# A change to a kernel

A Trainium2 kernel in Tile. Each change is traced through the code before it is run; then its result is given, and at the end why.

## The inputs

From the reference program:

~~~python
D_MODEL = 1024
BATCH = 1
SEQ = 1024
DEPTH = 2
HEAD_DIM = 64
D_MIX = D_MODEL
ATTN_WIDTH = D_MIX // 2
ATTN_Q_HEADS = ATTN_WIDTH // HEAD_DIM
ATTN_KV_HEADS = ATTN_Q_HEADS // 4
ATTN_GROUP = ATTN_Q_HEADS // ATTN_KV_HEADS
KV_WIDTH = ATTN_KV_HEADS * HEAD_DIM
WINDOW = 128
BLOCK = 128
ROPE_THETA = 500000.0
ROT_DIM = HEAD_DIM // 4
GM_WIDTH = D_MIX // 4
GM_HEADS = GM_WIDTH // HEAD_DIM
CHUNK = 128
CONV_CH = D_MIX - ATTN_WIDTH - GM_WIDTH
CONV_WIDTH = 31
CONV_PAD = CONV_WIDTH // 2
D_FF = ((8 * D_MODEL // 3 + 255) // 256) * 256
PLE_DIM = 256
EPS = 1e-6
NEG_INF = -1e30
Q_OFF = 0
K_OFF = Q_OFF + ATTN_WIDTH
V_OFF = K_OFF + KV_WIDTH
GM_OFF = V_OFF + KV_WIDTH
CONV_OFF = GM_OFF + 2 * GM_WIDTH
IN_COLS = CONV_OFF + 2 * CONV_CH
kernel_name = "hymba_style_hybrid_encoder_block"
_first_inputs = setup_inputs
_narrow_inputs = setup_inputs
~~~

The reference program's inputs, by name, type and shape:

~~~text
x: float32 [1, 1024, 1024]
p: float32 [2, 1, 1024, 256]
positions: int32 [1, 1024]
norm_mix_g: float32 [2, 1024]
w_in: float32 [2, 1024, 1792]
q_norm_g: float32 [2, 64]
k_norm_g: float32 [2, 64]
sink: float32 [2, 8]
gm_ln_g: float32 [2, 256]
gm_ln_b: float32 [2, 256]
gm_ws: float32 [2, 4, 128, 128]
gm_bs: float32 [2, 4, 128]
conv_w: float32 [2, 31, 256]
conv_b: float32 [2, 256]
conv_ln_g: float32 [2, 256]
conv_ln_b: float32 [2, 256]
out_norm_g: float32 [2, 1024]
w_out: float32 [2, 1024, 1024]
norm_ffn_g: float32 [2, 1024]
w_gate_up: float32 [2, 1024, 5632]
w_down: float32 [2, 2816, 1024]
ple_norm_g: float32 [2, 1024]
w_ple_gate: float32 [2, 1024, 1024]
w_ple_proj: float32 [2, 256, 1024]
~~~

## The kernel

This version passes the check below. Parts that the changes do not touch are left out, as marked.

~~~python
from contextlib import ExitStack
import concourse.bass as bass
import concourse.tile as tile
from concourse import mybir
from concourse.masks import make_identity
from concourse._compat import with_exitstack
F32 = mybir.dt.float32
F32R = mybir.dt.float32r
I32 = mybir.dt.int32
AF = mybir.ActivationFunctionType
ALU = mybir.AluOpType
AX = mybir.AxisListType
P = 128
S = 1024
D = 1024
NB = S // P
DEPTH = 2
NK = D // P
HD = 64
DFF = 2816
NF = DFF // P
CONV_W = 31
CONV_PAD = 15
PLE = 256
EPS = 1e-6
NEG = -1e30
K_OFF = 512
GU_OFF = 768
GV_OFF = 1024
CA_OFF = 1280
CG_OFF = 1536
INV_FREQ = (1.0, 0.1939227432012558, 0.03760603070259094, 0.007292664609849453,
            0.0014142135623842478, 0.00027424818836152554,
            5.3182957344688475e-05, 1.0313385246263351e-05)
TWO_PI_PARTS = (6.28125, 0.0019350051879882812, 3.019813448190689e-07, 1.0253376273028358e-11)
TWO_PI_ORDER = ((0, 0), (1, 0), (0, 1), (2, 0), (1, 1), (0, 2), (2, 1), (1, 2), (0, 3), (2, 2))
INV_2PI = 0.15915494309189535
MAGIC = 12582912.0
N_U = 37
N_T = 6
FG = 2
PLE_LAG = 1
N_AHEAD = 4
AHEAD = ((0, 1), (2,))
BEHIND = ((3,),)
CONV_RATE = 1.0
GM_RATE = 0.8
KV_RATE = 1.0
Q_RATE = 0.5
ATT_RATE = 1.5
ATT_EARLY = 0.3
HALF = (slice(0, 512), slice(512, 1024))
@with_exitstack
def tile_encoder_trunk(ctx: ExitStack, tc: tile.TileContext, x, p, positions, norm_mix_g, w_in,
                       q_norm_g, k_norm_g, sink, gm_ln_g, gm_ln_b, gm_ws, gm_bs, conv_w, conv_b,
                       conv_ln_g, conv_ln_b, out_norm_g, w_out, norm_ffn_g, w_gate_up, w_down,
                       ple_norm_g, w_ple_gate, w_ple_proj, out):
    nc = tc.nc
    cp = ctx.enter_context(tc.tile_pool(name="cp", bufs=1))
    sp = ctx.enter_context(tc.tile_pool(name="sp", bufs=6))
    up = ctx.enter_context(tc.tile_pool(name="up", bufs=N_U))
    tp = ctx.enter_context(tc.tile_pool(name="tp", bufs=N_T))
    wp = ctx.enter_context(tc.tile_pool(name="wp", bufs=3))
    ps_a = ctx.enter_context(tc.tile_pool(name="ps_a", bufs=3, space=bass.MemoryType.PSUM))
    ps_t = ctx.enter_context(tc.tile_pool(name="ps_t", bufs=4, space=bass.MemoryType.PSUM))
    ps_o = ctx.enter_context(tc.tile_pool(name="ps_o", bufs=1, space=bass.MemoryType.PSUM))
    dp = ctx.enter_context(tc.tile_pool(name="dp", bufs=1, space=bass.MemoryType.DRAM))
    uid = [0]
    def nm(s):
        uid[0] += 1
        return f"{s}_{uid[0]}"
    def U(name, dt=F32):
        return up.tile([P, 1024], dt, tag="u", name=nm(name))
    def T(name, dt=F32):
        return tp.tile([P, 512], dt, tag="tmp", name=nm(name))
    def BA():
        return ps_a.tile([P, 512], F32, tag="a", name=nm("pa"))
    def BO():
        return ps_o.tile([P, 512], F32, tag="o", name=nm("po"))
    def BT():
        return ps_t.tile([P, 512], F32, tag="t", name=nm("pt"))
    turn = [0]
    def BU():
        turn[0] = (turn[0] + 1) % 7
        return BT() if turn[0] % 2 else BA()
    def small(n, name="sm"):
        return sp.tile([P, n], F32, tag=f"s{n}", name=nm(name), bufs=32 if n == 4 else None)
    def f(ap):
        return ap.bitcast(F32)
    def copy_h(dst, src, scale=1.0):
        nc.scalar.activation(dst, src, AF.Copy, scale=scale)
    def sub_l(dst, src, h):
        nc.vector.tensor_tensor(out=dst, in0=src, in1=f(h), op=ALU.subtract)
    def scaled_l(dst, src, col, h):
        nc.vector.scalar_tensor_tensor(out=dst, in0=src, scalar=col, in1=f(h), op0=ALU.mult,
                                       op1=ALU.subtract)
    class Back:
        def __init__(self):
            self.jobs = []
        def add(self, gen, rate):
            self.jobs.append([gen, rate, 0.0])
            return gen
        def rate(self, gen, rate):
            for j in self.jobs:
                if j[0] is gen:
                    j[1] = rate
        def tick(self):
            for j in list(self.jobs):
                j[2] += j[1]
                while j[2] >= 1.0:
                    j[2] -= 1.0
                    if next(j[0], self) is self:
                        self.jobs.remove(j)
                        break
        def until(self, gen, cond):
            while not cond() and any(j[0] is gen for j in self.jobs):
                if next(gen, self) is self:
                    self.jobs[:] = [j for j in self.jobs if j[0] is not gen]
        def drain(self, gen=None):
            for j in list(self.jobs):
                if gen is None or j[0] is gen:
                    for _ in j[0]:
                        pass
                    self.jobs.remove(j)
    bg = Back()
    xin = []
    def x_load(c):
        raws = []
        for hb in range(2):
            raw = U("xin").rearrange("p (b m) -> p b m", b=4)
            nc.sync.dma_start(
                out=raw, in_=x[0, hb * 512:(hb + 1) * 512, c * 256:(c + 1) * 256]
                .rearrange("(b q) m -> q b m", q=P))
            raws.append(raw)
        xin.append(raws)
    rows0 = U("rows0")
    nc.scalar.dma_start(out=rows0[0:16, 0:P], in_=norm_mix_g.rearrange("l (k c) -> (l k) c", c=P))
    x_load(0)
    ident = cp.tile([P, P], F32, name="ident")
    make_identity(nc, ident)
    col_of = {"mix": (0, NK)}
    cols0 = cp.tile([P, 16], F32, name="cols0")
    pst = BT()
    nc.tensor.transpose(pst[:, 0:16], rows0[0:16, 0:P], ident[0:16, 0:16])
    nc.vector.tensor_copy(out=cols0, in_=pst[:, 0:16])
    def col(nme, layer, k):
        b, n = col_of[nme]
        c = b + layer * n + k
        return (cols0 if nme == "mix" else cols1)[:, c:c + 1]
    xd = dp.tile([NK, P, S], F32, name="xd")
    def load_w(src, shape, eng=None, heng=None):
        raw = wp.tile([P, 1024], F32, tag="raw", name=nm("raw"))
        h = wp.tile([P, 1024], F32R, tag="wh", name=nm("wh"))
        l = wp.tile([P, 1024], F32R, tag="wl", name=nm("wl"))
        a, b = shape
        nc.sync.dma_start(out=raw.rearrange("p (a b) -> p a b", a=a), in_=src)
        if heng is None:
            copy_h(h, raw)
        else:
            heng.tensor_copy(out=h, in_=raw)
        (eng or nc.vector).tensor_tensor(out=l, in0=raw, in1=f(h), op=ALU.subtract)
        return (h.rearrange("p (a b) -> p a b", a=a), l.rearrange("p (a b) -> p a b", a=a))
    def rows_of(w, r, n, c, m):
        return w[r:r + n * P, c:c + m].rearrange("(k q) m -> q k m", q=P)
    def step_mm(b, w, hl, first, last):
        wh, wl = w
        nc.tensor.matmul(b, lhsT=wh, rhs=hl[:, 0:512], start=first, stop=False)
        nc.tensor.matmul(b, lhsT=wh, rhs=hl[:, 512:1024], start=False, stop=False)
        nc.tensor.matmul(b, lhsT=wl, rhs=hl[:, 0:512], start=False, stop=last)
    def half_mm(bank, pairs, evac):
        b, n = bank(), len(pairs)
        for i, (w, hl) in enumerate(pairs):
            step_mm(b, w, hl, i == 0, i == n - 1)
            if i % 2 == 1:
                bg.tick()
        evac(b)
    class Norm:
        def __init__(self):
            self.hl = []
            st = U("st")
            self.s, self.bc = st[:, 0:512], st[:, 512:1024]
    def norm_add(n, X, nme, layer):
        m = len(n.hl)
        g = col(nme, layer, m)
        hl = U("hl", F32R)
        copy_h(hl[:, 0:512], X, g)
        scaled_l(hl[:, 512:1024], X, g, hl[:, 0:512])
        n.hl.append(hl)
        add_square(n, X, m)
    def add_square(n, X, m, eng=None):
        if m == 0:
            nc.scalar.activation(n.s, X, AF.Square)
        else:
            sq = T("sq")
            nc.scalar.activation(sq, X, AF.Square)
            (eng or nc.gpsimd).tensor_tensor(out=n.s, in0=n.s, in1=sq, op=ALU.add)
    def rsqrt_cols(dst, src, scale):
        t = small(dst.shape[-1], "ms")
        nc.vector.tensor_scalar(out=t, in0=src, scalar1=scale, scalar2=EPS, op0=ALU.mult,
                                op1=ALU.add)
        nc.gpsimd.tensor_tensor(out=dst, in0=t, in1=mhalf[:, 0:dst.shape[-1]], op=ALU.pow)
    def bcast_rows(r):
        ps = BT()
        for j in range(4):
            nc.tensor.transpose(ps[:, j * P:(j + 1) * P], r[:, j:j + 1].to_broadcast([P, P]),
                                ident)
        return ps
    def norm_end(n):
        ps = BO()
        for b in range(4):
            nc.tensor.matmul(ps[:, b:b + 1], lhsT=n.s[:, b * P:(b + 1) * P], rhs=ones, start=True,
                             stop=True)
        n.r = small(4, "rcol")
        rsqrt_cols(n.r, ps[:, 0:4], 1.0 / D)
        nc.scalar.copy(n.bc, bcast_rows(n.r))
    nrm = [Norm(), Norm()]
    w_first = [load_w(rows_of(w_in[0], 0, NK, c0, P), (NK, P)) for c0 in (CG_OFF, CA_OFF)]
    for c in range(1, 4):
        x_load(c)
    ones = cp.tile([P, 1], F32, name="ones")
    nc.vector.memset(ones, 1.0)
    par = cp.tile([P, 2], F32, name="par")
    nc.gpsimd.memset(par, 0.0)
    nc.gpsimd.memset(par[0:HD, 0:1], 1.0)
    nc.gpsimd.memset(par[HD:P, 1:2], 1.0)
    mhalf = cp.tile([P, 32], F32, name="mhalf")
    nc.vector.memset(mhalf, -0.5)
    mask = cp.tile([P, 384], F32, name="mask")
    nc.gpsimd.memset(mask, 0.0)
    nc.gpsimd.affine_select(out=mask, in_=mask, pattern=[[1, 384]], compare_op=ALU.is_ge,
                            fill=NEG, base=0, channel_multiplier=-1)
    nc.gpsimd.affine_select(out=mask, in_=mask, pattern=[[-1, 384]], compare_op=ALU.is_ge,
                            fill=NEG, base=256, channel_multiplier=1)
    rows1 = U("rows1")
    rows2 = U("rows2")
    r0 = 0
    for nme, src in (("ffn", norm_ffn_g), ("ple", ple_norm_g),
                     ("out", out_norm_g), ("cb", conv_b), ("clg", conv_ln_g),
                     ("clb", conv_ln_b)):
        n = DEPTH * src.shape[1] // P
        nc.gpsimd.dma_start(out=rows1[r0:r0 + n, 0:P],
                            in_=src.rearrange("l (k c) -> (l k) c", c=P))
        col_of[nme] = (r0, n // DEPTH)
        r0 += n
    nc.gpsimd.dma_start(out=rows1[r0:r0 + 8, 0:P], in_=gm_bs.rearrange("l h c -> (l h) c"))
    col_of["gbs"] = (r0, 4)
    r0 += 8
    n1 = r0
    nc.gpsimd.dma_start(out=rows2[0:124, 0:P],
                        in_=conv_w.rearrange("l t (c q) -> (l t c) q", q=P))
    cols1 = cp.tile([P, n1], F32, name="cols1")
    cols2 = cp.tile([P, 124], F32, name="cols2")
    qkg = cp.tile([P, DEPTH, 2, HD], F32, name="qkg")
    nsink = cp.tile([P, DEPTH, 8], F32, name="nsink")
    psink = cp.tile([P, DEPTH, 8], F32, name="psink")
    cosf = cp.tile([P, NB, 2, 8], F32, name="cosf")
    sinf = cp.tile([P, NB, 2, 8], F32, name="sinf")
    for i in range(DEPTH):
        nc.gpsimd.dma_start(out=qkg[:, i, 0, :], in_=q_norm_g[i:i + 1, :].to_broadcast([P, HD]))
        nc.gpsimd.dma_start(out=qkg[:, i, 1, :], in_=k_norm_g[i:i + 1, :].to_broadcast([P, HD]))
        nc.gpsimd.dma_start(out=psink[:, i, :], in_=sink[i:i + 1, :].to_broadcast([P, 8]))
    posi = U("posi", I32)[0:8, 0:P]
    nc.gpsimd.dma_start(out=posi, in_=positions.rearrange("o (b q) -> (o b) q", q=P))
    def setup_gen():
        pst = BO()
        nc.tensor.transpose(pst[:, 0:n1], rows1[0:n1, 0:P], ident[0:n1, 0:n1])
        nc.tensor.transpose(pst[:, 128:252], rows2[0:124, 0:P], ident[0:124, 0:124])
        nc.vector.tensor_copy(out=cols1, in_=pst[:, 0:n1])
        nc.vector.tensor_copy(out=cols2, in_=pst[:, 128:252])
        yield
        nc.vector.tensor_scalar(out=qkg[:, :, 0, :], in0=qkg[:, :, 0, :], scalar1=HD ** -0.5,
                                scalar2=None, op0=ALU.mult)
        nc.vector.tensor_scalar(out=nsink, in0=psink, scalar1=-1.0, scalar2=None, op0=ALU.mult)
        posf = U("posf")[0:8, 0:P]
        nc.vector.tensor_copy(out=posf, in_=posi)
        pst = BO()
        nc.tensor.transpose(pst[:, 0:8], posf, ident[0:8, 0:8])
        yield
        post = small(8, "post")
        nc.vector.tensor_copy(out=post, in_=pst[:, 0:8])
        freq = small(8, "freq")
        for j in range(8):
            nc.gpsimd.memset(freq[:, j:j + 1], INV_FREQ[j])
        rt = U("rt")
        ang, ka, kb, k2, red = (rt[:, i * 64:(i + 1) * 64] for i in range(5))
        v3 = lambda a: a.rearrange("p (b j) -> p b j", j=8)
        def addc(dst, src, c):
            nc.vector.tensor_scalar(out=dst, in0=src, scalar1=c, scalar2=None, op0=ALU.add)
        def reduce(n):
            nc.vector.tensor_copy(out=red, in_=ang)
            for a, b in TWO_PI_ORDER:
                if a < n:
                    nc.vector.scalar_tensor_tensor(out=red, in0=(ka, kb, k2)[a],
                                                   scalar=-TWO_PI_PARTS[b], in1=red, op0=ALU.mult,
                                                   op1=ALU.add)
        nc.vector.tensor_tensor(out=v3(ang), in0=post.unsqueeze(2).to_broadcast([P, 8, 8]),
                                in1=freq.unsqueeze(1).to_broadcast([P, 8, 8]), op=ALU.mult)
        nc.vector.tensor_scalar(out=kb, in0=ang, scalar1=INV_2PI, scalar2=None, op0=ALU.mult)
        addc(kb, kb, MAGIC * 2.0 ** 12)
        addc(kb, kb, -MAGIC * 2.0 ** 12)
        addc(ka, kb, MAGIC * 2.0 ** 20)
        addc(ka, ka, -MAGIC * 2.0 ** 20)
        nc.vector.tensor_tensor(out=kb, in0=kb, in1=ka, op=ALU.subtract)
        yield
        def sin_of(dst, shift):
            reduce(2)
            nc.vector.tensor_scalar(out=k2, in0=red, scalar1=INV_2PI, scalar2=shift, op0=ALU.mult,
                                    op1=ALU.add)
            addc(k2, k2, MAGIC)
            addc(k2, k2, -MAGIC)
            yield
            reduce(3)
            if shift:
                addc(red, red, 1.5707963267948966)
            nc.vector.tensor_scalar(out=red, in0=red, scalar1=3.1415925, scalar2=-3.1415925,
                                    op0=ALU.min, op1=ALU.max)
            nc.scalar.activation(dst, v3(red), AF.Sin)
        yield from sin_of(sinf[:, :, 1, :], 0.0)
        nc.vector.tensor_scalar(out=sinf[:, :, 0, :], in0=sinf[:, :, 1, :], scalar1=-1.0,
                                scalar2=None, op0=ALU.mult)
        yield
        yield from sin_of(cosf[:, :, 0, :], 0.25)
        nc.vector.tensor_copy(out=cosf[:, :, 1, :], in_=cosf[:, :, 0, :])
        yield
    b_first = [[BA(), BA()], [BT(), BT()]]
    def x_in(m):
        X = U("x0")
        g = col("mix", 0, m)
        for hf, sl in enumerate(HALF):
            ps = BT()
            for b in range(4):
                nc.tensor.transpose(ps[:, b * P:(b + 1) * P],
                                    xin[m // 2][hf][:, b, (m % 2) * P:(m % 2 + 1) * P], ident)
            hl = U("hl", F32R)
            copy_h(hl[:, 0:512], ps, g)
            scaled_l(hl[:, 512:1024], ps, g, hl[:, 0:512])
            nc.vector.tensor_copy(X[:, sl], ps)
            nrm[hf].hl.append(hl)
            add_square(nrm[hf], X[:, sl], m, nc.vector if m == NK - 1 else None)
        X0.append(X)
    X0 = []
    setup = setup_gen()
    x_in(0)
    for k in range(NK):
        if k + 1 < NK:
            x_in(k + 1)
        if k >= 3:
            next(setup, None)
        for (wh, wl), banks in zip(w_first, b_first):
            for hf in range(2):
                step_mm(banks[hf], (wh[:, k, :], wl[:, k, :]), nrm[hf].hl[k], k == 0, k == NK - 1)
    w_next = load_w(rows_of(w_in[0], 0, NK, CG_OFF + P, P), (NK, P))
    for m in range(NK):
        nc.sync.dma_start(out=xd[m], in_=X0[m])
    b_first.append([])
    for bank, hf in ((BA, 0), (BT, 1)):
        half_mm(bank, [((w_next[0][:, k, :], w_next[1][:, k, :]), nrm[hf].hl[k])
                       for k in range(NK)], b_first[2].append)
    for n in nrm:
        norm_end(n)
    for layer in range(DEPTH):
        for _ in setup:
            pass
        hl = [n.hl for n in nrm]
        rcol = [n.r for n in nrm]
        rbc = [n.bc for n in nrm]
        w_l = w_in[layer]
        mhl = [[None] * NK for _ in range(2)]
        def merge_out(kt, src, hf):
            g = col("out", layer, kt)
            t = mhl[hf][kt] = U("mhl", F32R)
            copy_h(t[:, 0:512], src, g)
            scaled_l(t[:, 512:1024], src, g, t[:, 0:512])
        glu, acc = [], []
        def taps(c):
            a = U("acc")
            acc.append(a)
            w0 = layer * 62 + c
            def wcol(t):
                return cols2[:, w0 + 2 * t:w0 + 2 * t + 1]
            nc.vector.tensor_scalar(out=a, in0=glu[c], scalar1=wcol(CONV_PAD),
                                    scalar2=col("cb", layer, c), op0=ALU.mult, op1=ALU.add)
            for t in range(CONV_W):
                d = t - CONV_PAD
                if d == 0:
                    continue
                lo, hi = max(0, -d), S - max(0, d)
                nc.vector.scalar_tensor_tensor(out=a[:, lo:hi], in0=glu[c][:, lo + d:hi + d],
                                               scalar=wcol(t), in1=a[:, lo:hi], op0=ALU.mult,
                                               op1=ALU.add)
                yield
        def conv_gen():
            yield from taps(0)
            yield from taps(1)
            yn = glu
            mv = sp.tile([P, 8, 2], F32, tag="cmv", name=nm("cmv"))
            for b2 in range(4):
                ps = BT()
                for b in range(2):
                    tb = b2 * 2 + b
                    for c in range(2):
                        nc.tensor.transpose(ps[:, b * 256 + c * P:b * 256 + (c + 1) * P],
                                            acc[c][:, tb * P:(tb + 1) * P], ident)
                dst = yn[b2 // 2][:, (b2 % 2) * 512:(b2 % 2 + 1) * 512]
                nc.scalar.copy(dst, ps)
                for b in range(2):
                    tb = b2 * 2 + b
                    st = sp.tile([P, 6], F32, tag="cst", name=nm("cst"))
                    nc.vector.bn_stats(out=st, in_=dst[:, b * 256:(b + 1) * 256])
                    nc.vector.bn_aggr(out=mv[:, tb, :], in_=st)
                yield
            r = small(8, "cr")
            rsqrt_cols(r, mv[:, :, 1], 1.0)
            yield
            for tb in range(NB):
                ysl = yn[tb // 4][:, (tb % 4) * 256:(tb % 4 + 1) * 256]
                nc.vector.tensor_scalar(out=ysl, in0=ysl, scalar1=mv[:, tb, 0:1],
                                        scalar2=r[:, tb:tb + 1], op0=ALU.subtract, op1=ALU.mult)
            yield
            oc = acc
            for c in range(2):
                for hb in range(2):
                    ps = BT()
                    for b in range(4):
                        nc.tensor.transpose(ps[:, b * P:(b + 1) * P],
                                            yn[hb][:, b * 256 + c * P:b * 256 + (c + 1) * P], ident)
                    nc.scalar.activation(oc[c][:, hb * 512:(hb + 1) * 512], ps, AF.Silu,
                                         bias=col("clb", layer, c), scale=col("clg", layer, c))
                    yield
            ps = BT()
            sq = []
            for c in range(2):
                sq.append(yn[c])
                nc.scalar.activation(sq[c], oc[c], AF.Square)
            yield
            nc.vector.tensor_tensor(out=sq[0], in0=sq[0], in1=sq[1], op=ALU.add)
            for b in range(NB):
                nc.tensor.matmul(ps[:, b:b + 1], lhsT=sq[0][:, b * P:(b + 1) * P], rhs=ones,
                                 start=True, stop=True)
            r = small(8, "cr2")
            rsqrt_cols(r, ps[:, 0:8], 1.0 / 256)
            yield
            for hb in range(2):
                bk = bcast_rows(r[:, hb * 4:hb * 4 + 4])
                sl = slice(hb * 512, (hb + 1) * 512)
                for c in range(2):
                    nc.vector.tensor_tensor(out=oc[c][:, sl], in0=oc[c][:, sl], in1=bk,
                                            op=ALU.mult)
                    merge_out(6 + c, oc[c][:, sl], hb)
                    yield
        def in_unit(c0, evac, banks=None):
            if banks:
                for hf, b in enumerate(banks):
                    evac(hf, b)
                return
            wh, wl = load_w(rows_of(w_l, 0, NK, c0, P), (NK, P))
            for hf in range(2):
                half_mm(BA, [((wh[:, k, :], wl[:, k, :]), hl[hf][k]) for k in range(NK)],
                        lambda b: evac(hf, b))
        for c in range(2):
            gs = [T("gs"), T("gs")]
            def ev_gate(hf, b):
                nc.vector.tensor_tensor(out=gs[hf], in0=b, in1=rbc[hf], op=ALU.mult)
                nc.scalar.activation(gs[hf], gs[hf], AF.Sigmoid)
                nc.gpsimd.tensor_tensor(out=gs[hf], in0=gs[hf], in1=rbc[hf], op=ALU.mult)
            in_unit(CG_OFF + c * P, ev_gate, b_first[2 * c] if layer == 0 else None)
            gl = U("glu")
            def ev_val(hf, b):
                nc.vector.tensor_tensor(out=gl[:, HALF[hf]], in0=b, in1=gs[hf], op=ALU.mult)
            in_unit(CA_OFF + c * P, ev_val, b_first[1] if c == 0 and layer == 0 else None)
            glu.append(gl)
            if c == 0:
                conv = bg.add(conv_gen(), CONV_RATE)
        def group(c0, evac):
            ws = [load_w(rows_of(w_l, kc * 512, 4, c0, 256), (4, 256), nc.gpsimd)
                  for kc in range(2)]
            for hb in range(2):
                banks = [BA(), BA()]
                for b in range(4):
                    o = banks[b // 2][:, (b % 2) * 256:(b % 2 + 1) * 256]
                    th, tl = (slice(p0 + b * P, p0 + (b + 1) * P) for p0 in (0, 512))
                    for k in range(NK):
                        wh, wl = (t[:, k % 4, :] for t in ws[k // 4])
                        x_ = hl[hb][k]
                        nc.tensor.matmul(o, lhsT=x_[:, th], rhs=wh, start=(k == 0), stop=False)
                        nc.tensor.matmul(o, lhsT=x_[:, th], rhs=wl, start=False, stop=False)
                        nc.tensor.matmul(o, lhsT=x_[:, tl], rhs=wh, start=False,
                                         stop=(k == NK - 1))
                        if k % 4 == 3:
                            bg.tick()
                    evac(hb, b, o)
        def gather_group(c0, func, name):
            z = [U(name), U(name)]
            def ev(hb, b, bank):
                nc.scalar.activation(z[hb][:, b * 256:(b + 1) * 256], bank, func,
                                     scale=rcol[hb][:, b:b + 1])
            group(c0, ev)
            return z
        wst = U("wst", F32R)
        def gm_weights():
            wsr = U("wsr")
            nc.scalar.dma_start(out=wsr[:, 0:512].rearrange("p (h q) -> p h q", h=4),
                                in_=gm_ws[layer].rearrange("h a b -> a h b"))
            ps = BT()
            for h in range(4):
                nc.tensor.transpose(ps[:, h * P:(h + 1) * P], wsr[:, h * P:(h + 1) * P], ident)
            copy_h(wst[:, 0:512], ps)
            sub_l(wst[:, 512:1024], ps, wst[:, 0:512])
        def gm_gen(zv, late):
            vn = []
            lng = U("lng")[:, 0:512].rearrange("p (t c) -> p t c", t=2)
            nc.scalar.dma_start(out=lng[:, 0, :],
                                in_=gm_ln_g[layer:layer + 1, :].to_broadcast([P, 256]))
            nc.scalar.dma_start(out=lng[:, 1, :],
                                in_=gm_ln_b[layer:layer + 1, :].to_broadcast([P, 256]))
            for hb in range(2):
                z3 = zv[hb].rearrange("p (b c) -> p b c", b=4)
                st = sp.tile([P, 4, 6], F32, tag="bst", name=nm("bst"))
                mv = sp.tile([P, 4, 2], F32, tag="bmv", name=nm("bmv"))
                for b in range(4):
                    nc.vector.bn_stats(out=st[:, b, :], in_=z3[:, b, :])
                    nc.vector.bn_aggr(out=mv[:, b, :], in_=st[:, b, :])
                r = small(4, "gr")
                rsqrt_cols(r, mv[:, :, 1], 1.0)
                yield
                for b in range(4):
                    nc.vector.tensor_scalar(out=z3[:, b, :], in0=z3[:, b, :],
                                            scalar1=mv[:, b, 0:1], scalar2=r[:, b:b + 1],
                                            op0=ALU.subtract, op1=ALU.mult)
                nc.gpsimd.tensor_tensor(out=z3, in0=z3,
                                        in1=lng[:, 0, :].unsqueeze(1).to_broadcast([P, 4, 256]),
                                        op=ALU.mult)
                nc.gpsimd.tensor_tensor(out=z3, in0=z3,
                                        in1=lng[:, 1, :].unsqueeze(1).to_broadcast([P, 4, 256]),
                                        op=ALU.add)
                yield
                gh, gl_ = U("gh", F32R), U("gl", F32R)
                copy_h(gh, zv[hb])
                sub_l(gl_, zv[hb], gh)
                vn.append((gh, gl_))
                yield
            while not late:
                yield
            zu, = late
            for hb in range(2):
                gh, gl_ = (t.rearrange("p (b c) -> p b c", b=4) for t in vn[hb])
                u3 = zu[hb].rearrange("p (b c) -> p b c", b=4)
                for h in range(4):
                    ps = BT()
                    o = ps[:, 0:256]
                    cs = slice(h * HD, (h + 1) * HD)
                    w_h, w_lo = wst[:, h * P:(h + 1) * P], wst[:, 512 + h * P:512 + (h + 1) * P]
                    nc.tensor.matmul(o, lhsT=w_h, rhs=gh[:, :, cs], start=True, stop=False)
                    nc.tensor.matmul(o, lhsT=w_h, rhs=gl_[:, :, cs], start=False, stop=False)
                    nc.tensor.matmul(o, lhsT=w_lo, rhs=gh[:, :, cs], start=False, stop=True)
                    nc.vector.scalar_tensor_tensor(out=u3[:, :, cs],
                                                   in0=o.rearrange("p (b c) -> p b c", b=4),
                                                   scalar=col("gbs", layer, h), in1=u3[:, :, cs],
                                                   op0=ALU.add, op1=ALU.mult)
                    yield
                sq = zv[hb]
                s4 = small(4, "gs4")
                for b in range(4):
                    nc.scalar.activation(sq[:, b * 256:(b + 1) * 256], u3[:, b, :], AF.Square,
                                         accum_out=s4[:, b:b + 1])
                r = small(4, "gr2")
                rsqrt_cols(r, s4, 1.0 / 256)
                yield
                for b in range(4):
                    nc.vector.tensor_scalar(out=u3[:, b, :], in0=u3[:, b, :],
                                            scalar1=r[:, b:b + 1], scalar2=None, op0=ALU.mult)
                for ft in range(2):
                    ps = BT()
                    for b in range(4):
                        nc.tensor.transpose(ps[:, b * P:(b + 1) * P],
                                            u3[:, b, ft * P:(ft + 1) * P], ident)
                    merge_out(4 + ft, ps, hb)
                    yield
        rqs = {}
        def head_prep(z4, nh, gi, hb, tmp, kv=None):
            n = 4 * nh
            sq = tmp[:, 0:n * HD]
            nc.scalar.activation(sq.rearrange("p (b h d) -> p b h d", b=4, d=HD), z4, AF.Square)
            ss = small(n, "ss")
            nc.vector.tensor_reduce(out=ss, in_=sq.rearrange("p (a d) -> p a d", d=HD), axis=AX.X,
                                    op=ALU.add)
            r = small(n, "hr")
            rsqrt_cols(r, ss, 1.0 / HD)
            yield
            if gi == 0:
                rqs[kv, hb] = r
            else:
                nc.vector.tensor_tensor(
                    out=z4, in0=z4,
                    in1=r.rearrange("p (b h) -> p b h", b=4).unsqueeze(3)
                    .to_broadcast([P, 4, nh, HD]), op=ALU.mult)
            g = qkg[:, layer, gi, :].unsqueeze(1).to_broadcast([P, nh, HD])
            for b in range(4):
                nc.gpsimd.tensor_tensor(out=z4[:, b], in0=z4[:, b], in1=g, op=ALU.mult)
            yield
            t1 = tmp[:, 0:n * 16].rearrange("p (b h d) -> p b h d", b=4, d=16)
            t2 = tmp[:, 512:512 + n * 16].rearrange("p (b h d) -> p b h d", b=4, d=16)
            cs = cosf[:, hb * 4:hb * 4 + 4].rearrange("p b t j -> p b (t j)")
            sn = sinf[:, hb * 4:hb * 4 + 4]
            nc.gpsimd.tensor_tensor(out=t1, in0=z4[:, :, :, 0:16],
                                    in1=cs.unsqueeze(2).to_broadcast([P, 4, nh, 16]), op=ALU.mult)
            for t in range(2):
                nc.gpsimd.tensor_tensor(
                    out=t2[:, :, :, t * 8:(t + 1) * 8],
                    in0=z4[:, :, :, (1 - t) * 8:(2 - t) * 8],
                    in1=sn[:, :, t, :].unsqueeze(2).to_broadcast([P, 4, nh, 8]), op=ALU.mult)
# ... lines 612 to 614 left out
        def kv_gen(zkv):
# ... lines 616 to 619 left out
            for hb in range(2):
# ... lines 621 to 625 left out
                sub_l(vls, vv, vhs)
                kn = z4[:, :, 0:128].rearrange("p b (h d) -> p b h d", d=HD)
                tmp = U("ktmp")
                yield from head_prep(kn, 2, 1, hb, tmp)
# ... lines 630 to 632 left out
                for h in range(2):
                    copy_h(kd[:, :, h], kn[:, :, h].unsqueeze(2).to_broadcast([P, 4, 2, HD]))
                sub_l(kl, kn, kd[:, :, :, 0, :])
                yield
                for i, dst in enumerate((khh[0], khh[1], kll)):
                    ps = BT()
                    for b in range(4):
                        src = f(kd[:, b, i]) if i < 2 else kl[:, b]
                        nc.tensor.transpose(ps[:, b * P:(b + 1) * P],
                                            src.rearrange("p t d -> p (t d)"), ident)
                    copy_h(dst[:, hb * 512:(hb + 1) * 512], ps)
                    yield
        def q_gen(kv):
            for hb in range(2):
                yield from head_prep(zqs[kv][hb].rearrange("p (b h d) -> p b h d", b=4, d=HD), 4, 0,
                                     hb, U("qtmp"), kv)
        zqs = [None, None]
        ro = {}
        merged = set()
        dens = {}
        qts = {}
        def q_split(kv, b2):
            src = zqs[kv][b2 // 2].rearrange("p (b h d) -> p b h d", b=4, d=HD)
            src = src[:, (b2 % 2) * 2:(b2 % 2) * 2 + 2]
            qs = U("qs", F32R)
# ... lines 658 to 671 left out
        def span(b):
            lo, hi = max(b - 1, 0), min(b + 1, NB - 1)
            return lo, hi - lo + 1
        class Att:
            def __init__(self, kv, b):
                self.kv, self.b = kv, b
                self.lo, self.nk = span(b)
                self.W = self.nk * P
                self.hs = slice(kv * 4, kv * 4 + 4)
            def begin(self):
                self.mx = small(4, "mx")
                self.sc = [U("sc")[:, 0:768].rearrange("p (g k) -> p g k", g=2)
                           for _ in range(2)]
            def s(self, g):
                return self.sc[g // 2][:, g % 2, 0:self.W]
            def score(self, g):
                kv, b, W = self.kv, self.b, self.W
                ks = slice(self.lo * P, self.lo * P + W)
                mo = (self.lo - (b - 1)) * P
                hr = slice(kv * HD, (kv + 1) * HD)
                ps = BT()
                lq = qts[kv, b // 2][:, (b % 2) * 512 + g * P:(b % 2) * 512 + (g + 1) * P]
# ... lines 694 to 701 left out
            def peak(self):
                hb, b4 = self.b // 4, self.b % 4
                if hb not in dens:
                    dens[hb] = (sp.tile([P, 4, 8], F32, tag="den", name=nm("den"), bufs=2),
                                sp.tile([P, 4, 8], F32, tag="es", name=nm("es"), bufs=2))
# ... lines 707 to 715 left out
            def exp(self, g):
                nc.scalar.activation(self.s(g), self.s(g), AF.Exp, bias=self.nmx[:, g:g + 1],
                                     scale=self.rq[:, g:g + 1], accum_out=self.den[:, g:g + 1])
                if g == 3:
                    nc.scalar.activation(self.es, self.es, AF.Exp)
            def turn(self, kb):
                if kb >= self.nk:
                    return
                if kb == 0:
                    self.pT = {}
                ps = BT()
                for g in range(4):
                    nc.tensor.transpose(ps[:, g * P:(g + 1) * P],
                                        self.sc[g // 2][:, g % 2, kb * P:(kb + 1) * P], ident)
                pT = self.pT[kb] = U("pT", F32R)
                copy_h(pT[:, 0:512], ps)
                sub_l(pT[:, 512:1024], ps, pT[:, 0:512])
            def value(self, kb):
                if kb >= self.nk:
                    return
                if kb == 0:
                    self.po = BO()
                vh, vl, po, pT = kvt["vh"], kvt["vl"], self.po, self.pT.pop(kb)
                vs = slice((self.lo + kb) * P + self.kv * HD, (self.lo + kb) * P + (self.kv + 1) * HD)
                nc.tensor.matmul(po[0:HD, :], lhsT=vh[:, vs], rhs=pT[:, 0:512],
                                 start=(kb == 0), stop=False)
                nc.tensor.matmul(po[0:HD, :], lhsT=vh[:, vs], rhs=pT[:, 512:1024],
                                 start=False, stop=False)
                nc.tensor.matmul(po[0:HD, :], lhsT=vl[:, vs], rhs=pT[:, 0:512],
                                 start=False, stop=(kb == self.nk - 1))
            def out(self):
                kv, b = self.kv, self.b
                if (kv, b // 4) not in ro:
                    ro[kv, b // 4] = U("ro")
                r4 = ro[kv, b // 4].rearrange("p (t b q) -> p t b q", t=2, b=4)
                p4 = self.po.rearrange("p (t e q) -> p t e q", t=2, e=2)
                for e in range(2):
                    nc.scalar.copy(r4[e * HD:(e + 1) * HD, :, b % 4, :], p4[0:HD, :, e, :])
        def merge_attn(hb):
            den, es = dens[hb]
            rd = sp.tile([P, 4, 8], F32, tag="rd", name=nm("rd"), bufs=2)
# ... lines 757 to 759 left out
            for b2 in range(2):
                nc.vector.tensor_copy(out=fx[b2].rearrange("p (b h d) -> p b h d", b=2, d=HD),
                                      in_=rd[:, b2 * 2:b2 * 2 + 2].unsqueeze(3)
                                      .to_broadcast([P, 2, 8, HD]))
            yield
            os = [ro[kt // 2, hb][:, (kt % 2) * 512:(kt % 2 + 1) * 512] for kt in range(4)]
            s, t = T("as"), T("at")
            for kt, o in enumerate(os):
# ... lines 768 to 771 left out
                nc.vector.tensor_tensor(out=o, in0=o, in1=ps, op=ALU.mult)
                nc.scalar.activation(t if kt else s, o, AF.Square)
                if kt:
                    nc.gpsimd.tensor_tensor(out=s, in0=s, in1=t, op=ALU.add)
# ... lines 776 to 790 left out
        def att_gen():
# ... lines 792 to 795 left out
            def at(i):
                return items[i] if 0 <= i < n else None
            def aside():
                while side:
                    if next(side[0], bg) is bg:
                        side.pop(0)
                    else:
                        break
            yield from q_split(0, 0)
            for t in range(n + 3):
                while zqs[at(t + 1).kv if at(t + 1) else 0] is None:
                    yield
                x, y, z, w = at(t), at(t - 1), at(t - 2), at(t - 3)
# ... lines 809 to 881 left out
        X = [[None] * NK for _ in range(2)]
        nrm = [Norm(), Norm()]
        def wo_first():
            for mp in range(4):
                wh, wl = load_w(rows_of(w_out[layer], 512, 4, mp * 256, 256), (4, 256), nc.gpsimd,
                                nc.vector)
                for m in (2 * mp, 2 * mp + 1):
                    cs = slice((m % 2) * P, (m % 2 + 1) * P)
                    xr = wp.tile([P, 1024], F32, tag="raw", name=nm("xr"))
                    nc.sync.dma_start(out=xr, in_=xd[m])
                    for hf, sl in enumerate(HALF):
                        def ev(b):
                            nc.vector.tensor_tensor(out=xr[:, sl], in0=b, in1=xr[:, sl],
                                                    op=ALU.add)
# ... lines 896 to 898 left out
        def wo_second(hf):
# ... lines 900 to 910 left out
                    def ev(b):
                        nc.vector.tensor_tensor(out=xo, in0=b, in1=xo, op=ALU.add)
                    half_mm(BA, [((wh[:, k, cs], wl[:, k, cs]), mhl[hf][k]) for k in range(4)], ev)
                    norm_add(nrm[hf], xo, "ffn", layer)
            norm_end(nrm[hf])
        nx = [None, None]
        def gate_up(fi, halves, bank, eng):
            acts, s = {}, {}
            def ff_unit(c0, evac):
                wh, wl = load_w(rows_of(w_gate_up[layer], 0, NK, c0, P), (NK, P), eng, eng and nc.vector)
                for hf in halves:
                    half_mm(bank, [((wh[:, k, :], wl[:, k, :]), nrm[hf].hl[k]) for k in range(NK)],
                            lambda b: evac(hf, b))
            def ev_gate(hf, b):
                t = s[hf] = T("sg")
                bc = nrm[hf].bc
                nc.vector.tensor_tensor(out=t, in0=b, in1=bc, op=ALU.mult)
                nc.scalar.activation(t, t, AF.Silu)
                nc.gpsimd.tensor_tensor(out=t, in0=t, in1=bc, op=ALU.mult)
            def ev_up(hf, b):
                t = s[hf]
                a = acts[hf] = U("act", F32R)
                nc.vector.tensor_tensor(out=t, in0=b, in1=t, op=ALU.mult)
                copy_h(a[:, 0:512], t)
                sub_l(a[:, 512:1024], t, a[:, 0:512])
            ff_unit(fi * P, ev_gate)
            ff_unit(DFF + fi * P, ev_up)
            return acts
        def down(fs, acts, halves, bank, eng, last):
            ws = [load_w(rows_of(w_down[layer], fi * P, 1, 0, D), (1, D), eng, eng and nc.vector)
# ... lines 941 to 947 left out
                    def ev(b):
                        nc.vector.tensor_tensor(out=xo, in0=b, in1=xo, op=ALU.add)
# ... lines 950 to 953 left out
        pend = []
        def ffn(fs, halves, bank=BU, eng=None, last=()):
            acts = [gate_up(fi, halves, bank, eng) for fi in fs]
            flush()
            pend.append((fs, acts, halves, bank, eng, last))
        def flush():
            if pend:
                a = pend.pop()
                down(*a)
                for hf in a[-1]:
                    norm_end(nx[hf])
# ... lines 965 to 975 left out
        for f0 in rest:
            ffn(range(f0, min(f0 + FG, NF)), (0, 1), last=(0,) if f0 == rest[-1] else ())
        for f0 in range(0, N_AHEAD, FG):
            ffn(range(f0, min(f0 + FG, N_AHEAD)), (1,), last=(1,) if f0 + FG >= N_AHEAD else ())
        pT = [[U("pT2", F32R) for _ in range(2)] for _ in range(2)]
        for hf in range(2):
            raw = wp.tile([P, 1024], F32, tag="raw", name=nm("pin"))
# ... lines 983 to 995 left out
        for c in range(2):
            raw = wp.tile([P, 1024], F32, tag="raw", name=nm("praw"))
# ... lines 998 to 1002 left out
        last = layer == DEPTH - 1
        nrm = [None, None]
        def ple(hf):
            n = nx[hf]
# ... lines 1007 to 1009 left out
            def finish(m, xo, cs):
                if not last:
                    nc.sync.dma_start(out=xd[m, :, HALF[hf]], in_=xo)
                    norm_add(nrm[hf], xo, "mix", layer + 1)
                    return
                o = T("o")
                ps = BT()
# ... lines 1017 to 1022 left out
            for m in range(NK):
# ... lines 1024 to 1027 left out
                def ev_gate(b):
                    nc.vector.tensor_tensor(out=s, in0=b, in1=n.bc, op=ALU.mult)
                    nc.scalar.activation(s, s, AF.Sigmoid)
                def ev_proj(b):
                    nc.vector.tensor_tensor(out=s, in0=b, in1=s, op=ALU.mult)
                bank = BA if last else BU
                half_mm(bank, [((wh[:, k, :], wl[:, k, :]), n.hl[k]) for k in range(NK)], ev_gate)
                half_mm(bank, [((pw[c][0][:, cs], pw[c][1][:, cs]), pT[hf][c]) for c in range(2)],
# ... lines 1036 to 1046 left out
_INS = ['x', 'p', 'positions', 'norm_mix_g', 'w_in', 'q_norm_g', 'k_norm_g', 'sink', 'gm_ln_g',
        'gm_ln_b', 'gm_ws', 'gm_bs', 'conv_w', 'conv_b', 'conv_ln_g', 'conv_ln_b', 'out_norm_g',
        'w_out', 'norm_ffn_g', 'w_gate_up', 'w_down', 'ple_norm_g', 'w_ple_gate', 'w_ple_proj']
_OUTS = [((1, S, D), 'float32')]
def kernel(**inputs):
# ... lines 1052 to 1058 left out
    for name in _INS:
        a = _np.ascontiguousarray(inputs[name])
        arrays[f"in_{name}_dram"] = a
        args.append(nc.dram_tensor(f"in_{name}_dram", a.shape, _mybir.dt.from_np(a.dtype),
                                   kind="ExternalInput").ap())
    for i, (shape, dtype) in enumerate(_OUTS):
        dt = _mybir.dt.from_np(_np.dtype(dtype))
        args.append(nc.dram_tensor(f"out_{i}_dram", shape, dt, kind="ExternalOutput").ap())
    with _tile.TileContext(nc, schedule_with_timeline_sim=True) as tc:
        tile_encoder_trunk(tc, *args)
    r = _run(nc, [arrays], core_ids=[0])
    return r.results[0]["out_0_dram"]
~~~

## The check

Each version is built for the chip and then run in the instruction-level simulator with its race detector on. The run must end, and the outputs must be finite and agree with the reference within bounds. A version can fail by a data race, a semaphore race, a deadlock, NaN or inf, wrong values, a read of memory that it has not written, or a refusal by the build. The simulator fills memory that was never written with NaN and refuses most reads of bytes that still belong to an earlier tile. Tile gives a tile its slot at its first write; tiles of one tag take their slots in the order in which the code first writes them, while other ready work may be reordered; a deadlock over slots is found when the kernel is built. The race detector takes semaphore waits and drains, with what follows from them, as order. Queue order serves between TensorE's matmuls and transposes, except in the row-tile case below; on another engine it does not order a compute instruction's write after an earlier compute instruction's read, whatever the distance. It also counts as data races, when nothing orders them, two engines on one PSUM bank and 32-partition quadrant, reads included; two matmuls from different row tiles of one tiling mode into one bank and quadrant; and two Pool instructions in which different Q7 cores both read or both write the same 16 partitions, the cores being counted from each operand's start partition. A wait on an engine's compute instruction covers its earlier compute instructions. Most reads of SBUF or PSUM bytes last written under another tensor's name are refused, padding included.

## Change 1, to the kernel above

~~~diff
--- before.py
+++ after.py
@@ -36,7 +36,7 @@
 TWO_PI_ORDER = ((0, 0), (1, 0), (0, 1), (2, 0), (1, 1), (0, 2), (2, 1), (1, 2), (0, 3), (2, 2))
 INV_2PI = 0.15915494309189535
 MAGIC = 12582912.0
-N_U = 37
+N_U = 38
 N_T = 6
 FG = 2
 PLE_LAG = 1
~~~

### Trace

1. The diff has one hunk. `N_U = 37` becomes `N_U = 38`. It feeds only `up = ctx.enter_context(tc.tile_pool(name="up", bufs=N_U))`, the SBUF pool whose single tag is "u", with tiles of `[P, 1024]` in F32, F32R or I32. No PSUM bank, semaphore, index or shape is touched.

2. Slot rotation. `def U(name, dt=F32): return up.tile([P, 1024], dt, tag="u", ...)` gives every U tile one slot of 1024 × 4 = 4096 B per partition. With 37 slots, the 38th first write waits for a release; with 38, the 39th does. First trips: `rows0`, then the two `xin` tiles of `x_load(0)`, take three slots. In the middle, `hl`, `acc`, `glu`, `sc` and `pT` tiles draw from the same ring. The last ones are `pT2` and the ple stage's tiles. Could one more slot create a cycle of waits? First writes keep their code order, and each wait is on a release no later than before, so the extra slot only relaxes waits. No deadlock comes from it.

3. Stale bytes. Does a larger ring let a partial read meet NaN? `rows0[0:16, 0:P]`, `rows1[0:n1, 0:P]`, `rows2[0:124, 0:P]` and `posi` `[0:8, 0:P]` are read in exactly the ranges their DMAs write. The `rt` slices are written before `reduce` reads them: `red` by the copy from `ang`, `ka` and `kb` by the `addc` chain, `k2` by its `tensor_scalar`. None relies on a previous occupant, so slot identity does not matter in the printed code.

4. Space is what remains. The question: does another 4096 B per partition fit? The Trainium skill (SBUF page) gives 224 KiB active less 16 KiB of DMA-descriptor scratch, about 208 KiB usable, which is 212992 B. The large pools:
 - up: 38 × 4096 = 155648.
 - tp: 6 × 512 × 4 = 12288.
 - wp: bufs=3, tags raw, wh, wl, each 4096: 9 × 4096 = 36864. `xr`, `pin` and `praw` share tag raw.
 Sum: 204800, leaving 8192 for cp and sp.

5. cp, printed tiles, unpadded: ident 512, cols0 64, ones 4, par 8, mhalf 128, mask 1536. `cols1` has n1 = 16+16+16 (ffn, ple, out) + 4+4+4 (cb, clg, clb) + 8 (gbs) = 68 columns, 272 B. cols2 496, qkg 2·2·64·4 = 1024, nsink 64, psink 64, cosf 8·2·8·4 = 512, sinf 512. Total 5196. With each tile rounded up to 32 B, ones and par become 32 each, cols1 288 and cols2 512: total 5280.

6. sp, bufs=6 unless given. Tag s4 has `bufs=32 if n == 4`: 32 × 16 = 512 raw, 32 × 32 = 1024 padded. s8: 6 × 32 = 192. s16, from `head_prep` with nh = 4 and n = 16: 6 × 64 = 384. cmv 6 × 64 = 384. cst 6 × 24 = 144 raw, 192 padded. bst 6 × 96 = 576. bmv 6 × 32 = 192. den, es and rd, two buffers of 128 each: 768. Total 3152 raw, 3712 padded.

7. Totals. Raw: 204800 + 5196 + 3152 = 213148, which is 156 B above 212992. Padded: 204800 + 5280 + 3712 = 213792, 800 B above. Left-out lines can only add tiles. With N_U = 37 the same sums are 209052 and 209696, both under the limit, with 3940 and 3296 B spare; either is less than one 4096 B slot. This agrees with the passing kernel and makes 37 the largest ring that fits.

8. Could some tag in the sum be absent or shared? s16 is reached from `q_gen`, whose `head_prep(..., 4, 0, hb, ...)` call is printed. den and es are created in `peak` and rd in `merge_attn`, each with bufs=2 and separate tags. cst and cmv are in `conv_gen`, bst and bmv in `gm_gen`. All pools enter through `ctx.enter_context` at the top of the kernel and stay open together, so none overlays another. The bodies partly left out cannot lower the sum.

9. PSUM is unchanged: 3 + 4 + 1 = 8 banks. Operand legality and engine order are untouched.

10. Weighing: the only fault found is the space total, over the limit by 156 B raw and 800 B padded. It would be met at allocation, before any instruction is simulated, on every schedule. The remaining doubt is the exact usable limit, which the skill gives as approximate. The forecast is a refusal by the build for lack of SBUF space.

Verdict before the run: the build refuses it (chance of passing: 5 in 100).

### Result

The version was refused by the build.

~~~text
ValueError: Not enough space for pool "wp" with 36 kb per partition, max_allocated=0 in MemoryType.SB. There was 35.0625 kb per partition left
  Pool allocated at kernel.py:63
  line 1068, in kernel: tile_encoder_trunk(tc, *args)
~~~

## Trying a fix

Step 7 found it: "wp" needs 36 kb (36864 B), 35.0625 kb (35904 B) is left, so 960 B is missing against its padded 800. Tags bst, cst, cmv and bmv hold six buffers each, more than their short lives need; cutting those frees the space with `N_U = 38` kept.

~~~diff
--- before.py
+++ after.py
@@ -394,5 +394,5 @@
             yield from taps(1)
             yn = glu
-            mv = sp.tile([P, 8, 2], F32, tag="cmv", name=nm("cmv"))
+            mv = sp.tile([P, 8, 2], F32, tag="cmv", name=nm("cmv"), bufs=1)
             for b2 in range(4):
                 ps = BT()
@@ -406,5 +406,5 @@
                 for b in range(2):
                     tb = b2 * 2 + b
-                    st = sp.tile([P, 6], F32, tag="cst", name=nm("cst"))
+                    st = sp.tile([P, 6], F32, tag="cst", name=nm("cst"), bufs=1)
                     nc.vector.bn_stats(out=st, in_=dst[:, b * 256:(b + 1) * 256])
                     nc.vector.bn_aggr(out=mv[:, tb, :], in_=st)
@@ -516,6 +516,6 @@
             for hb in range(2):
                 z3 = zv[hb].rearrange("p (b c) -> p b c", b=4)
-                st = sp.tile([P, 4, 6], F32, tag="bst", name=nm("bst"))
-                mv = sp.tile([P, 4, 2], F32, tag="bmv", name=nm("bmv"))
+                st = sp.tile([P, 4, 6], F32, tag="bst", name=nm("bst"), bufs=1)
+                mv = sp.tile([P, 4, 2], F32, tag="bmv", name=nm("bmv"), bufs=2)
                 for b in range(4):
                     nc.vector.bn_stats(out=st[:, b, :], in_=z3[:, b, :])
~~~

The cuts free 480 B (bst), 320 (cmv), 160 padded or 120 raw (cst) and 128 (bmv): 1088 or 1048 B, above the missing 960. Each `st` is dead before the next one is written, and one `conv_gen` per layer holds one cmv. The new risk is a slot wait: bmv lives over yields, but a single `gm_gen`, likely in the left-out lines, holds one at a time. First writes stay in code order, so no cycle is expected. Chance of passing: 90 in 100.

The patched version passed the check.

The run confirms that the pools now fit with `N_U = 38`, and that no slot deadlock or race is found; it was not run on a chip. The patch cures the fault by freeing space. It gives up spare buffers: on the tags with one buffer, the first write into a tile now waits for the last read of the tile before it. The four cuts were not tested apart. The single `gm_gen` was a guess at left-out lines.

## Why change 1 failed

The deciding rule is that a pool must fit in what the pools placed before it leave; it comes from the message. The SBUF page's approximate 208 KiB gives the scale. With 37 slots 40000 B would have been left for `wp`, 3136 B more than its nine tiles of 4096 B need. That margin protected the passing kernel, and it is smaller than one slot.

On a chip. The build refuses this version, so no program exists and nothing reaches a chip.

The trace in hindsight. The forecast was right, and steps 4 to 7 decided it by adding the pools in bytes. Step 7's padded shortfall of 800 B is a lower bound, since it says "Left-out lines can only add tiles"; its padded spare of 3296 B with 37 slots is likewise an upper bound. The 160 B of difference are likely in the limit itself, which the skill gives as approximate. The refusal left steps 2 and 3, on deadlock and stale bytes, untested; the patched version ran with 38 slots and passed, which agrees with both.

To carry over. When a change enlarges an SBUF pool, add every SBUF pool in bytes, small tags rounded to 32 B included, and compare the spare with the bytes that the change adds.
